# A change to a kernel

A Trainium2 kernel in Tile. Each change is traced through the code before it is run; then its result is given, and at the end why.

## The inputs

From the reference program:

~~~python
D_MODEL = 1024
BATCH = 1
SEQ = 1024
DEPTH = 1
CHUNK = 64
Q_BLOCK = 128
PLE_DIM = 256
EPS = 1e-6
MLA_HEADS = 8
QK_NOPE = 64
QK_ROPE = 32
V_HEAD = 64
Q_LORA = 256
KV_LORA = 128
MLA_WIDTH = MLA_HEADS * V_HEAD
ROPE_THETA = 10000.0
LRU_WIDTH = D_MODEL - MLA_WIDTH
LRU_BLOCKS = 8
LRU_BLOCK = LRU_WIDTH // LRU_BLOCKS
LRU_CONV = 4
LRU_C = 8.0
D_FF = 2816
FFN_CONV = 3
IN_SPLITS = (Q_LORA, Q_LORA + KV_LORA, Q_LORA + KV_LORA + QK_ROPE,
             Q_LORA + KV_LORA + QK_ROPE + LRU_WIDTH)
IN_COLS = Q_LORA + KV_LORA + QK_ROPE + 2 * LRU_WIDTH
kernel_name = 'hybrid_mla_rglru_block'
_first_inputs = setup_inputs
~~~

The reference program's inputs, by name, type and shape:

~~~text
x: float32 [1, 1024, 1024]
p: float32 [1, 1, 1024, 256]
positions: int32 [1, 1024]
g_mix: float32 [1, 1024]
w_in: float32 [1, 1024, 1440]
g_cq: float32 [1, 256]
w_uq: float32 [1, 256, 768]
g_ckv: float32 [1, 128]
w_ukv: float32 [1, 128, 1024]
g_qn: float32 [1, 96]
g_kn: float32 [1, 96]
w_lru_conv: float32 [1, 4, 512]
b_lru_conv: float32 [1, 512]
w_lru_r: float32 [1, 8, 64, 64]
b_lru_r: float32 [1, 512]
w_lru_i: float32 [1, 8, 64, 64]
b_lru_i: float32 [1, 512]
lru_lambda: float32 [1, 512]
g_attn_out: float32 [1, 512]
g_lru_out: float32 [1, 512]
w_out: float32 [1, 1024, 1024]
g_ffn: float32 [1, 1024]
w_up: float32 [1, 1024, 5632]
w_ffn_conv: float32 [1, 3, 5632]
b_ffn_conv: float32 [1, 5632]
w_down: float32 [1, 2816, 1024]
g_ple: float32 [1, 1024]
w_ple_gate: float32 [1, 1024, 1024]
b_ple_gate: float32 [1, 1024]
w_ple: float32 [1, 256, 1024]
~~~

## The kernel

This version passes the check below. Parts that the changes do not touch are left out, as marked.

~~~python
import math
import numpy as np
import concourse.bacc as bacc
import concourse.bass as bass
import concourse.tile as tile
from concourse import mybir
from concourse.bass_utils import run_bass_kernel_spmd
from concourse.masks import make_identity
F32 = mybir.dt.float32
F32R = mybir.dt.float32r
I32 = mybir.dt.int32
AF = mybir.ActivationFunctionType
ALU = mybir.AluOpType
AX = mybir.AxisListType
PSUM = bass.MemoryType.PSUM
P = 128
S = 1024
D = 1024
HALF = 512
NT = S // P
NK = D // P
EPS = 1e-6
H = 8
NOPE, ROPE, QK = 64, 32, 96
CQ, CKV = 256, 128
A1 = CQ + CKV + ROPE
# ... lines 27 to 33 stand in the diff
UNITS = 12
TURN_AT = (-14.2, -16.95, -6.2, -8.45)
PROBS_AT = (-12.7, -10.2, -9.7, -5.7, -4.45, -3.2, -5.45, -1.95)
BLOCK_AT = (-4.25, -4.12, -3.25, -1.25, -0.25, 0.0, 2.0, 2.88, 4.5, 3.5, 6.0, 6.5)
WEIGH_AT = (-2.25, -1.12, 0.25, 1.12, 1.75, 4.0, 4.5, 5.75, 6.5, 7.25, 8.0, 9.25)
EMBED_AT = (-1.0, 3.25)
MIX_AT = (4, 6, 7, 8)
INV_FREQ = [float(v) for v in 10000.0 ** (-np.arange(ROPE // 2) / (ROPE // 2))]
COLS = {}
NCOL = 0
for _name, _n in (("g_mix", NK), ("g_ffn", NK), ("g_ple", NK), ("b_gate", NK), ("cw0", 2 * NF), ("cw1", 2 * NF),
                  ("cw2", 2 * NF), ("cb", 2 * NF), ("lw0", NL), ("lw1", NL), ("lw2", NL), ("lw3", NL), ("lb", NL),
                  ("b_r", NL), ("b_i", NL), ("lam", NL), ("g_attn", NL), ("g_lru", NL), ("g_cq", 2), ("g_ckv", 1),
# ... lines 47 to 50 left out
def pieces(value, bits):
    out = []
    for b in bits:
# ... lines 54 to 56 left out
        out.append(float(np.float32(v)))
        value -= out[-1]
    return out
class Block:
    def __init__(self, tc, i, out):
        self.tc, self.nc, self.i, self.out = tc, tc.nc, i, out
    def pool(self, name, bufs, side="left", **kw):
        cm = self.tc.tile_pool(name=name, bufs=bufs, side=side, reuse_waits="tile", **kw)
        return cm, cm.__enter__()
    def close(self, cm):
        cm.__exit__(None, None, None)
    def banks(self, **tags):
        for cm in reversed(self.c_ps):
            self.close(cm)
        self.c_ps = []
        self.tags = dict(tags, st=1)
        self.ps = {"st": self.st}
        for tag in tags:
            cm, self.ps[tag] = self.pool("ps_" + tag, 1, space=PSUM)
            self.c_ps.append(cm)
    def acc(self, tag):
        return self.ps[tag].tile([P, S if tag == "big" else HALF], F32, tag=tag, name=tag, bufs=self.tags[tag])
# ... lines 79 to 87 stand in the diff
    def scaled(self, src, gain, hi, lo):
        self.nc.scalar.activation(hi, src, AF.Copy, scale=gain)
        self.nc.vector.scalar_tensor_tensor(out=lo, in0=src, scalar=gain, in1=hi.bitcast(F32), op0=ALU.mult, op1=ALU.subtract)
    def wload(self, src, pool=None, tag=None, bufs=1):
        raw = self.w.tile([P, S], F32, tag="wraw", name="wraw", bufs=3)
        self.nc.sync.dma_start(out=raw, in_=src)
        if pool is None:
            hi = self.w.tile([P, S], F32R, tag="whi", name="whi", bufs=2)
            lo = self.w.tile([P, S], F32R, tag="wlo", name="wlo", bufs=2)
        else:
            hi, lo = (pool.tile([P, S], F32R, tag=tag, name="w" + z, bufs=bufs) for z in "hl")
        self.split(raw, hi, lo)
        return hi, lo
    def three(self, w, x, kw, kx):
        wh, wl = w
        xh, xl = x
        return [(wh[kw], xh[kx]), (wh[kw], xl[kx]), (wl[kw], xh[kx])]
    def stats(self, ssum, width, s=None):
        nc = self.nc
        ps = self.acc("st")
        n = HALF // P
        for t in range(n):
            nc.tensor.matmul(ps[:, t:t + 1], lhsT=ssum[:, t * P:(t + 1) * P], rhs=self.ones, start=True, stop=True)
        ms = self.nv.tile([P, n], F32, tag="ms", name="ms", bufs=2)
        nc.vector.tensor_scalar(out=ms, in0=ps[:, :n], scalar1=1.0 / width, scalar2=EPS, op0=ALU.mult, op1=ALU.add)
# ... lines 113 to 116 left out
    def spread(self, s, tag="st"):
        nc = self.nc
        n = HALF // P
        hi, lo = (self.nv.tile([P, n], F32R, tag="s" + z, name="s" + z, bufs=2) for z in "hl")
        nc.vector.tensor_copy(hi, s)
        nc.vector.tensor_tensor(out=lo, in0=s, in1=hi.bitcast(F32), op=ALU.subtract)
        ps = self.acc(tag)
        for j, (z, t, bufs) in enumerate(((hi, "dg", 1), (lo, "sq", NTMP))):
            dg = self.n.tile([P, HALF], F32R, tag=t, name="dg", bufs=bufs)
            nc.vector.tensor_tensor(out=dg.rearrange("p (a b) -> p a b", a=n), in0=self.ident.unsqueeze(1).to_broadcast([P, n, P]),
                                    in1=z.bitcast(F32).unsqueeze(2).to_broadcast([P, n, P]), op=ALU.mult)
            nc.tensor.matmul(ps, lhsT=self.ones_r, rhs=dg, start=j == 0, stop=j == 1)
        return ps
    def build(self):
# ... lines 131 to 133 left out
        cw, self.w = self.pool("wstream", 1)
        cn, self.n = self.pool("norm", 1)
        c_st, self.st = self.pool("ps_st", 1, space=PSUM)
        self.c_ps = []
        self.banks(big=3, bc=1)
        cd, self.dr = self.pool("spill", 1, space=bass.MemoryType.DRAM)
# ... lines 140 to 143 left out
        self.ffn()
        self.ple()
        self.close(cd)
# ... lines 147 to 168 left out
    def project(self):
# ... lines 170 to 175 left out
        ps = [self.acc("big") for _ in range(first)]
        raws = [self.w.tile([P, S], F32, tag="wraw", name="wraw", bufs=3) for _ in range(first)]
        w = [[self.w.tile([P, S], F32R, tag=f"w{z}", name=f"w{z}", bufs=2) for z in ("hi", "lo")] for _ in range(first)]
# ... lines 179 to 186 left out
        ssum = self.yss = self.yp.tile([P, S], F32, name="yss")
        for k in range(NK):
            if k == 0:
                piece(0, 0, 2)
            raw = rp.tile([P, S], F32, tag="xraw", name="xraw", bufs=4)
            x.append((xp.tile([P, S], F32R, name=f"xh{k}"), xp.tile([P, S], F32R, name=f"xl{k}")))
# ... lines 193 to 203 left out
            else:
                sq = rp.tile([P, S], F32, tag="xsq", name="xsq", bufs=2)
# ... lines 206 to 209 left out
        for k, j in ((k, j) for k in range(NK) for j in range(first)):
            for n, kind in enumerate(((0, 0), (0, 1), (1, 0))):
                for h in range(2):
                    hs = slice(h * HALF, (h + 1) * HALF)
# ... lines 214 to 217 left out
        def input_scale():
            for h, t in enumerate(("bc", "st")):
                nc.scalar.copy(self.rb[:, h * HALF:(h + 1) * HALF], self.spread(rx[h], t))
        self.softplus()
        self.close(cr)
# ... lines 223 to 225 left out
        def w1a():
            for k in range(NK):
                wr = self.w.tile([P, A1], F32, tag="wraw", name="w1raw", bufs=3)
                nc.sync.dma_start(out=wr, in_=self.i["w1a"][k])
                w1.append((ap.tile([P, A1], F32R, name=f"w1h{k}"), ap.tile([P, A1], F32R, name=f"w1l{k}")))
                self.split(wr, *w1[k])
        self.lru(x, w, ps, w1a, input_scale)
        self.banks(a=3, t=2, bc=1)
        self.close(cl)
        ck, kp = self.pool("low", 1, side="right")
        uq = []
        for k in range(2):
            wr = self.w.tile([P, H * QK], F32, tag="wraw", name="uqraw", bufs=3)
            nc.sync.dma_start(out=wr, in_=self.i["w_uq"][k])
            uq.append((kp.tile([P, H * QK], F32R, name=f"uqh{k}"), kp.tile([P, H * QK], F32R, name=f"uql{k}")))
            self.scaled(wr, self.col("g_cq", k), *uq[k])
        wr = self.w.tile([P, S], F32, tag="wraw", name="ukvraw", bufs=3)
        nc.sync.dma_start(out=wr, in_=self.i["w_ukv"])
        ukv = (kp.tile([P, S], F32R, name="ukvh"), kp.tile([P, S], F32R, name="ukvl"))
        self.scaled(wr, self.col("g_ckv"), *ukv)
# ... lines 246 to 250 left out
        self.add = self.c.tile([P, NT, 2], F32, name="add")
        cT = []
        for t in range(NT):
            ps = self.acc("a")
            tt = slice(t * P, (t + 1) * P)
            rx = self.rx[:, t:t + 1]
            self.chain(ps[:, :A1], [z for k in range(NK) for z in (
# ... lines 258 to 260 left out
            sq = self.n.tile([P, HALF], F32, tag="sq", name="sqa", bufs=NTMP)
            nc.scalar.activation(sq[:, :A1], ps[:, :A1], AF.Square, scale=rx)
            for j, (a, b) in enumerate(((0, CQ), (CQ, CQ + CKV), (CQ + CKV, A1))):
                nc.vector.reduce_sum(out=self.ss[:, t, j:j + 1], in_=sq[:, a:b], axis=AX.X)
            nc.scalar.activation(self.kr[:, t, :], ps[:, CQ + CKV:A1], AF.Copy, scale=rx)
            tp = self.acc("t")
            for j in range(3):
                nc.tensor.transpose(out=tp[:, j * P:(j + 1) * P], in_=cr[:, j * P:(j + 1) * P], identity=self.ident)
            cT.append([kp.tile([P, 3, P], F32R, name=f"c{z}{t}") for z in "hl"])
            self.split(tp[:, :3 * P].rearrange("p (j q) -> p j q", j=3), *cT[t])
            if t == 3:
                self.token_scales(0)
            if t == 6:
                for h in range(2):
                    self.stats(self.yss[:, h * HALF:(h + 1) * HALF], NL * P, self.ry[:, 4 * h:4 * h + 4])
        self.token_scales(1)
        self.close(ca)
        self.close(cx)
# ... lines 279 to 285 stand in the diff
        self.v = [self.m1.tile([P, S], F32R, tag="m", name=f"v{t}", bufs=NK).rearrange("p (h d) -> p h d", h=H)
                  for t in range(NT)]
        for t in range(NT):
            self.qkv(t, cT[t], uq, ukv)
        self.close(ck)
        self.close(cy)
    def softplus(self):
        nc = self.nc
        V = nc.vector
        m = lambda n: self.c.tile([P, NL], F32, name=n)
        lam = self.par[:, COLS["lam"][0]:COLS["lam"][1]]
        al, z, den, s2, acc, sp, spn, eb = m("al"), m("z"), m("den"), m("s2"), m("lacc"), m("sp"), m("spn"), m("eb")
        V.tensor_scalar(out=al, in0=lam, scalar1=-1.0, scalar2=None, op0=ALU.mult)
        V.tensor_tensor(out=al, in0=al, in1=lam, op=ALU.min)
        V.memset(eb, math.e)
        nc.gpsimd.tensor_tensor(out=z, in0=eb, in1=al, op=ALU.pow)
        V.tensor_scalar(out=den, in0=z, scalar1=2.0, scalar2=None, op0=ALU.add)
        V.reciprocal(out=den, in_=den)
        V.tensor_tensor(out=z, in0=z, in1=den, op=ALU.mult)
        V.tensor_tensor(out=s2, in0=z, in1=z, op=ALU.mult)
        V.memset(acc, 1.0 / 17)
        for d in (15, 13, 11, 9, 7, 5, 3, 1):
            V.tensor_tensor(out=acc, in0=acc, in1=s2, op=ALU.mult)
            V.tensor_scalar(out=acc, in0=acc, scalar1=1.0 / d, scalar2=None, op0=ALU.add)
        V.tensor_tensor(out=acc, in0=acc, in1=z, op=ALU.mult)
        V.tensor_scalar(out=al, in0=lam, scalar1=-1.0, scalar2=0.0, op0=ALU.mult, op1=ALU.max)
        V.tensor_scalar(out=al, in0=al, scalar1=8.0, scalar2=None, op0=ALU.mult)
        V.scalar_tensor_tensor(out=sp, in0=acc, scalar=16.0, in1=al, op0=ALU.mult, op1=ALU.add)
        V.tensor_scalar(out=spn, in0=sp, scalar1=-1.0, scalar2=None, op0=ALU.mult)
        self.sp, self.spn = sp, spn
    def lru(self, x, ws, done, then, scale):
        nc, l = self.nc, self.l
        V = nc.vector
        L = lambda n, dt=F32: l.tile([P, S], dt, tag="L", name=n, bufs=NLRU)
        A = lambda n, dt=F32: l.tile([P, S], dt, tag="A", name=n, bufs=15 - NLRU)
        graw = self.w.tile([P, S], F32, tag="wraw", name="graw", bufs=3)
        nc.sync.dma_start(out=graw, in_=self.i["w_ri"])
        gw = (l.tile([P, S], F32R, name="gwh"), l.tile([P, S], F32R, name="gwl"))
        self.split(graw, *gw)
        self.y = []
        def product(n, between=None):
            if n >= 2 * NL:
                return
            w = ws.pop(0) if ws else self.wload(self.i["w1b"][n])
            done.append(self.acc("big"))
            for h in range(2):
                hs = slice(h * HALF, (h + 1) * HALF)
                self.chain(done[n][:, hs], [z for k in range(NK) for z in self.three(
                    w, x[k], (slice(None), slice(k * P, (k + 1) * P)), (slice(None), hs))])
                if between and h == 0:
                    between()
        def conv(c):
            if c == NL:
# ... lines 339 to 341 left out
            nc.scalar.activation(xc, u, AF.Identity, bias=self.col("lb", c), scale=self.col("lw3", c))
            for d in (1, 2, 3):
                V.scalar_tensor_tensor(out=xc[:, d:], in0=u[:, :S - d], scalar=self.col(f"lw{3 - d}", c),
# ... lines 345 to 347 left out
        def gelu_in(c):
            gl = L("gl")
# ... lines 350 to 354 left out
        for c in range(NL):
            xc, xch, xcl = nxt
            gl = gls[c]
            gates = []
            for j, b in ((0, "b_r"), (1, "b_i")):
                g = slice((2 * c + j) * P, (2 * c + j + 1) * P)
                o = L(b)
                for h in range(2):
                    hs = slice(h * HALF, (h + 1) * HALF)
# ... lines 364 to 389 left out
            self.y.append(self.dr.tile([P, 2, S], F32, name=f"y{c}"))
# ... lines 391 to 398 left out
    def rope_tables(self):
        nc, c = self.nc, self.c
        V = nc.vector
# ... lines 402 to 407 left out
        V.tensor_tensor(out=r, in0=posf.unsqueeze(2).to_broadcast(shape),
                        in1=self.row[:, 2 * ROPE:].unsqueeze(1).to_broadcast(shape), op=ALU.mult)
        n = [rp.tile(shape, F32, name=f"n{j}") for j in range(2)]
        magic = 1.5 * 2.0 ** 23
        big = 2 * math.pi * 4096
# ... lines 413 to 430 left out
        V.tensor_scalar(out=r, in0=r, scalar1=lim, scalar2=-lim, op0=ALU.min, op1=ALU.max)
        sin, cos, m = (rp.tile(shape, F32, name=z) for z in ("sin", "cos", "m"))
        V.tensor_scalar(out=m, in0=r, scalar1=-1.0, scalar2=None, op0=ALU.mult)
        V.tensor_tensor(out=m, in0=m, in1=r, op=ALU.max)
        V.tensor_scalar(out=m, in0=m, scalar1=-1.0, scalar2=math.pi / 2, op0=ALU.mult, op1=ALU.add)
# ... lines 436 to 442 left out
            Sn = self.yp.tile([P, NT, ROPE], F32, name="S" + nm)
# ... lines 444 to 451 left out
        V = nc.vector
# ... lines 453 to 455 left out
        V.tensor_scalar(out=skv, in0=self.ss[:, t, 1], scalar1=1.0 / CKV, scalar2=EPS, op0=ALU.mult, op1=ALU.add)
        nc.gpsimd.tensor_tensor(out=skv, in0=skv, in1=self.mhalf[:, t], op=ALU.pow)
        V.tensor_scalar(out=self.add[:, t, 0], in0=self.ss[:, t, 0], scalar1=EPS / CQ, scalar2=EPS * EPS, op0=ALU.mult, op1=ALU.add)
        V.tensor_scalar(out=self.add[:, t, 1], in0=self.ss[:, t, 2], scalar1=1.0 / QK, scalar2=EPS, op0=ALU.mult, op1=ALU.add)
        C, Sn = self.rope[1]
        kr, krr = self.kr[:, t, :], self.krr[:, t, :]
        tmp = self.n.tile([P, HALF], F32, tag="sq", name="krt", bufs=NTMP)[:, :NT // 2 * ROPE].rearrange("p (t d) -> p t d", d=ROPE)
        V.tensor_tensor(out=krr, in0=kr, in1=C[:, t, :], op=ALU.mult)
        V.tensor_tensor(out=tmp[:, :, :hr], in0=kr[:, :, hr:], in1=Sn[:, t, :hr], op=ALU.mult)
        V.tensor_tensor(out=tmp[:, :, hr:], in0=kr[:, :, :hr], in1=Sn[:, t, hr:], op=ALU.mult)
        V.tensor_tensor(out=krr, in0=krr, in1=tmp, op=ALU.add)
    def rsqrt(self, out, x, tmp):
        nc = self.nc
        V = nc.vector
        nc.scalar.activation(tmp, x, AF.Sqrt)
        V.reciprocal(out=out, in_=tmp)
        V.scalar_tensor_tensor(out=tmp, in0=out, scalar=-0.5, in1=out, op0=ALU.mult, op1=ALU.mult)
        V.tensor_tensor(out=tmp, in0=tmp, in1=x, op=ALU.mult)
        V.scalar_tensor_tensor(out=out, in0=tmp, scalar=1.5, in1=out, op0=ALU.add, op1=ALU.mult)
    def qkv(self, t, c, uq, ukv):
        nc, n = self.nc, self.n
        V, G = nc.vector, nc.gpsimd
# ... lines 478 to 482 left out
        for j in range(2):
# ... lines 484 to 489 left out
            sq = n.tile([P, HALF], F32, tag="sq", name="sqq", bufs=NTMP)
# ... lines 491 to 497 left out
        sq = n.tile([P, HALF], F32, tag="sq", name="sqk", bufs=NTMP)
        nc.scalar.activation(sq, pkv[0], AF.Square, scale=skv)
        V.reduce_sum(out=ms[:, 1, :], in_=sq.rearrange("p (h d) -> p h d", d=NOPE), axis=AX.X)
        V.scalar_tensor_tensor(out=ms, in0=ms, scalar=1.0 / QK, in1=self.add[:, t, :].unsqueeze(2).to_broadcast([P, 2, H]),
                               op0=ALU.mult, op1=ALU.add)
# ... lines 503 to 509 left out
        V.scalar_tensor_tensor(out=k[:, :, :NOPE], in0=pkv[0].rearrange("p (h d) -> p h d", d=NOPE), scalar=skv,
                               in1=rk.unsqueeze(2).to_broadcast([P, H, NOPE]), op0=ALU.mult, op1=ALU.mult)
        G.tensor_tensor(out=k[:, :, NOPE:], in0=bc(self.krr[:, t, :], ROPE), in1=rk.unsqueeze(2).to_broadcast([P, H, ROPE]),
                        op=ALU.mult)
        pv = pkv[1].rearrange("p (h d) -> p h d", d=64)
        nc.scalar.activation(v[:, :, :64], pv, AF.Copy, scale=skv)
        V.scalar_tensor_tensor(out=v[:, :, 64:], in0=pv, scalar=skv, in1=v[:, :, :64].bitcast(F32),
                               op0=ALU.mult, op1=ALU.subtract)
        C, Sn = self.rope[0]
        tmp = n.tile([P, HALF], F32, tag="sq", name="rot", bufs=NTMP)
        t1, t2 = (tmp[:, a * H * ROPE:(a + 1) * H * ROPE].rearrange("p (h d) -> p h d", d=ROPE) for a in range(2))
        G.tensor_tensor(out=t1, in0=q[:, :, NOPE:], in1=bc(C[:, t, :], ROPE), op=ALU.mult)
        G.tensor_tensor(out=t2[:, :, :hr], in0=q[:, :, NOPE + hr:], in1=bc(Sn[:, t, :hr], hr), op=ALU.mult)
        G.tensor_tensor(out=t2[:, :, hr:], in0=q[:, :, NOPE:NOPE + hr], in1=bc(Sn[:, t, hr:], hr), op=ALU.mult)
        G.tensor_tensor(out=q[:, :, NOPE:], in0=t1, in1=t2, op=ALU.add)
    def attention(self):
        nc = self.nc
        V = nc.vector
# ... lines 528 to 530 left out
        V.tensor_tensor(out=ksc, in0=self.col("g_qn"), in1=self.col("g_kn"), op=ALU.mult)
        V.tensor_scalar(out=ksc, in0=ksc, scalar1=float(QK ** -0.5), scalar2=None, op0=ALU.mult)
        self.at = [atp.tile([P, S], F32, name=f"at{c}") for c in range(NL)]
        self.banks(p0=1, p1=1, p2=1, big=2)
# ... lines 535 to 541 left out
        mask = self.w.tile([P, S], F32, tag="wraw", name="mask", bufs=3)
# ... lines 543 to 545 left out
        mask = self.w.tile([P, S], F32, tag="wraw", name="mask", bufs=3)
# ... lines 547 to 550 left out
        self.pr, self.pt, self.o, self.ssum, self.rs = {}, {}, {}, {}, {}
# ... lines 552 to 560 left out
        for at, f, args in zip(MIX_AT, (self.mix_attn, self.mix_attn, self.mix_lru, self.mix_attn), ((0, 0), (1, 0), (0,), (2, 0))):
# ... lines 562 to 565 left out
        for _, f, args in sorted(jobs, key=lambda j: j[0]):
# ... lines 567 to 580 left out
    def turn(self, h, what, g):
        nc, tp = self.nc, self.tp
        ps = self.turned()
        src = self.q if what == "q" else self.k
        for j in range(4):
            nc.tensor.transpose(out=ps[:QK, j * P:(j + 1) * P], in_=src[4 * g + j][:, h, :], identity=self.ident)
        if what == "q":
            self.qT[h, g] = self.qb[g]
            self.split(ps[:QK, :], *(z[:QK] for z in self.qT[h, g]))
        else:
            self.kT[h] = self.kb[h % 2]
            hs = slice(g * HALF, (g + 1) * HALF)
            self.scaled(ps[:QK, :], self.ksc[:QK], *(z[:QK, hs] for z in self.kT[h]))
    def probs(self, h, qt):
        nc = self.nc
        V = nc.vector
# ... lines 597 to 601 left out
        sc = self.acc("big").rearrange("p (a b) -> p a b", a=2)[:, :np_, :w]
        for a in range(np_):
            ks = slice(a * w, (a + 1) * w)
            self.chain(sc[:, a, :], [(q[0], kT[0][:, ks]), (q[0][:QK], kT[1][:, ks]), (q[1], kT[0][:QK, ks])])
        st = self.nv.tile([P, 3], F32, tag="st", name="st", bufs=6)
        pr = self.tp.tile([P, HALF * np_], F32, tag=f"pr{np_}", name="pr", bufs=4)
        pv = pr[:, :kend].rearrange("p (a b) -> p a b", a=np_)
        V.tensor_scalar(out=pv, in0=sc, scalar1=self.nrq[:, qt, h:h + 1], scalar2=None, op0=ALU.mult, op1=ALU.min,
                        accum_out=st[:, 0:1])
        nc.scalar.activation(pv, pv, AF.Exp, bias=st[:, 0:1], scale=-1.0, accum_out=st[:, 1:2])
        V.reciprocal(out=st[:, 2:3], in_=st[:, 1:2])
        nc.gpsimd.tensor_scalar(out=pr[:, :kend], in0=pr[:, :kend], scalar1=st[:, 2:3], scalar2=1.0, op0=ALU.mult, op1=ALU.mult)
        self.pr[h, qt] = pr
    def turn_probs(self, h, g, kt):
        nc = self.nc
        j0 = max(0, kt - 4 * g)
        ps = self.turned()
# ... lines 619 to 624 left out
        self.split(ps[:, a:], ph[:, a:], pl[:, a:])
        self.pt[h, g, kt] = a, ph, pl
    def weigh(self, h, g, kt):
        nc = self.nc
        if kt == 4 * g + 3:
            self.rot.append(self.obank)
            self.obank = self.rot.pop(0)
            self.o[g] = self.acc(self.obank)
        o = self.o[g]
        a, ph, pl = self.pt.pop((h, g, kt))
        for n, x in enumerate((ph, pl)):
            nc.tensor.matmul(o[:, a:], lhsT=self.v[kt][:, h, :], rhs=x[:, a:], start=kt == 4 * g + 3 and n == 0,
                             stop=kt == 0 and n == 1, skip_group_check=True)
        if kt == 0:
            b = slice(64 * (h % 2), 64 * (h % 2) + 64)
            oc, om = (self.tp.tile([P, HALF], F32, tag=z, name=z, bufs=1) for z in ("oc", "om"))
            nc.scalar.copy(oc, o)
            nc.sync.dma_start(out=om[b], in_=oc[64 - b.start:128 - b.start])
            nc.gpsimd.tensor_tensor(out=self.at[h // 2][b, g * HALF:(g + 1) * HALF], in0=oc[b], in1=om[b], op=ALU.add)
    def mix(self):
        nc = self.nc
        self.banks(at=3, lru=3, bc=1)
# ... lines 647 to 655 stand in the diff
            nc.scalar.copy(rl[h], self.spread(self.ry[:, 4 * h:4 * h + 4], "bc"))
        for h in range(2):
            hs = slice(h * HALF, (h + 1) * HALF)
            for k in range(NK):
                nc.sync.dma_start(out=self.x1[k][h], in_=self.i["xT"][k][:, hs])
            if h == 0:
                self.load_wout(range(WOUT_EARLY, NK))
            part = lambda c, ks: [z for k in ks for z in self.three(
                ws[c], mx[k][h], (slice(None), slice(k * P, (k + 1) * P)), slice(None))]
            at = []
            for c in range(NK + 2):
                if c < NK:
                    ps = self.acc("lru")
                    self.chain(ps, part(c, range(NL, NK)))
                    V.tensor_tensor(out=ps, in0=ps, in1=rl[h], op=ALU.mult)
                    V.tensor_tensor(out=self.x1[c][h], in0=ps, in1=self.x1[c][h], op=ALU.add)
                    at.append(self.acc("at"))
                    self.chain(at[c], part(c, range(NL)))
                if c == 1:
                    self.measure("at", h, NL * P)
                if c == 2:
                    self.scale("at", h)
# ... lines 678 to 692 stand in the diff
        for c in cs:
            wr = self.w.tile([P, S], F32, tag="wraw", name="woraw", bufs=3)
            self.nc.sync.dma_start(out=wr, in_=self.i["w_out"][c])
            self.wo.append((self.wop.tile([P, S], F32R, name=f"woh{c}"), self.wop.tile([P, S], F32R, name=f"wol{c}")))
            self.split(wr, *self.wo[c])
    def pair(self, h):
        m = self.m[h].tile([P, S], F32R, tag="m", name="m", bufs=NK)
        return m[:, :HALF], m[:, HALF:]
    def mix_lru(self, h):
        for c in range(NL):
            m = self.m[h].tile([P, S], F32R, tag="m", name="m", bufs=NK)
            self.nc.sync.dma_start(out=m.bitcast(F32).rearrange("p (j t) -> p j t", j=2),
                                   in_=self.y[c][:, :, h * HALF:(h + 1) * HALF])
            self.mx[NL + c][h] = m[:, :HALF], m[:, HALF:]
    def mix_attn(self, c, h):
        x = self.at[c][:, h * HALF:(h + 1) * HALF]
        self.mx[c][h] = self.pair(h)
        self.scaled(x, self.col("g_attn", c), *self.mx[c][h])
        self.square(("at", h), c, x)
    def square(self, key, k, x, pool=False):
        nc = self.nc
        if k == 0:
            sq = self.n.tile([P, HALF], F32, tag="ssum", name="ssum", bufs=2)
        else:
            sq = self.n.tile([P, HALF], F32, tag="sq", name="sq", bufs=NTMP)
        nc.scalar.activation(sq, x, AF.Square)
        if k == 0:
# ... lines 720 to 803 stand in the diff
        ps = self.turned()
        self.chain(ps, [q for k in range(2) for q in self.three(self.we, self.pp[k], (slice(None), slice(k * P, (k + 1) * P)),
                                                                (slice(None), hs))])
        o = self.w.tile([P, HALF], F32, tag="wraw", name="eo", bufs=3)
        nc.scalar.copy(o, ps)
        nc.sync.dma_start(out=self.e[c][:, hs], in_=o)
    def ple(self):
# ... lines 811 to 839 stand in the diff
        self.close(self.c_ff)
        self.close(self.c_x1)
        self.close(self.c_m0)
        self.close(self.c_ew)
        self.close(self.c_m1)
def block_kernel(tc, i, out):
    Block(tc, i, out).build()
def layout(x, p, positions, g_mix, w_in, g_cq, w_uq, g_ckv, w_ukv, g_qn, g_kn, w_lru_conv, b_lru_conv, w_lru_r, b_lru_r,
           w_lru_i, b_lru_i, lru_lambda, g_attn_out, g_lru_out, w_out, g_ffn, w_up, w_ffn_conv, b_ffn_conv, w_down, g_ple,
           w_ple_gate, b_ple_gate, w_ple):
    c = np.ascontiguousarray
    f32 = np.float32
    def cols(a):
        return np.asarray(a).reshape(-1, P).T
# ... lines 854 to 861 left out
    for name, v in (("g_mix", g_mix), ("g_ffn", g_ffn), ("g_ple", g_ple), ("b_gate", b_ple_gate), ("cb", b_ffn_conv),
# ... lines 863 to 865 left out
    for j in range(3):
        setc(f"cw{j}", cols(w_ffn_conv[0][j]))
# ... lines 868 to 880 left out
    w_ri = np.zeros((P, NL, 2, P), f32)
    for j, w in enumerate((w_lru_r, w_lru_i)):
        w = np.asarray(w[0])
        for b in range(2 * NL):
            a = 64 * (b % 2)
            w_ri[a:a + 64, b // 2, j, a:a + 64] = w[b]
    up = blocks(w_up[0])
    up = c(up.reshape(2, NF, P, D).transpose(1, 0, 2, 3).reshape(2 * NF, P, D))
    return {
        "xT": c(np.asarray(x[0]).T.reshape(NK, P, S)),
        "pT": c(np.asarray(p[0, 0]).T.reshape(2, P, S)),
        "pos": c(np.asarray(positions[0]).reshape(NT, P).T),
        "par": par, "row": c(row), "mask": mask,
        "w1a": c(w_in[:, :A1].reshape(NK, P, A1)), "w1b": w1b, "w_ri": w_ri.reshape(P, S),
        "w_uq": c(np.asarray(w_uq[0]).reshape(2, P, H * QK)), "w_ukv": c(ukv),
        "w_out": blocks(w_out[0]), "w_up": up, "w_down": c(np.asarray(w_down[0]).reshape(NF, P, D)),
        "w_gate": blocks(w_ple_gate[0]), "w_ple": blocks(w_ple[0]),
# ... lines 898 to 908 left out
~~~

## The check

Each version is built for the chip and then run in the instruction-level simulator with its race detector on. The run must end, and the outputs must be finite and agree with the reference within bounds. A version can fail by a data race, a semaphore race, a deadlock, NaN or inf, wrong values, a read of memory that it has not written, or a refusal by the build. The simulator fills memory that was never written with NaN and refuses most reads of bytes that still belong to an earlier tile. Tile gives a tile its slot at its first write; tiles of one tag take their slots in the order in which the code first writes them, while other ready work may be reordered; a deadlock over slots is found when the kernel is built.

## Change 1, to the kernel above

~~~diff
--- before.py
+++ after.py
@@ -27,7 +27,6 @@
 NL = 4
 FF = 2816
 NF = FF // P
-GROUP = 2
 NTMP = 4
 NLRU = 13
 WOUT_EARLY = 5
@@ -79,9 +78,9 @@
     def col(self, name, j=0, rows=P):
         a = COLS[name][0] + j
         return self.par[:rows, a:a + 1]
-    def chain(self, out, terms, start=True, stop=True):
+    def chain(self, out, terms, start=True, stop=True, **kw):
         for n, (w, x) in enumerate(terms):
-            self.nc.tensor.matmul(out, lhsT=w, rhs=x, start=start and n == 0, stop=stop and n == len(terms) - 1)
+            self.nc.tensor.matmul(out, lhsT=w, rhs=x, start=start and n == 0, stop=stop and n == len(terms) - 1, **kw)
     def split(self, src, hi, lo, pool=False):
         self.nc.scalar.copy(hi, src)
         (self.nc.gpsimd if pool else self.nc.vector).tensor_tensor(out=lo, in0=src, in1=hi.bitcast(F32), op=ALU.subtract)
@@ -279,7 +278,6 @@
         self.banks(q=3, kv=4)
         self.c_m1, self.m1 = self.pool("m1", 1)
         self.c_ew, self.ew = self.pool("ew", 1)
-        self.ew.tile([P, 512], F32, name="pad1")
         self.c_qk, qkp = self.pool("qk", 1)
         self.q = [qkp.tile([P, H, QK], F32, name=f"q{t}") for t in range(NT)]
         self.k = [qkp.tile([P, H, QK], F32, name=f"k{t}") for t in range(NT)]
@@ -647,9 +645,10 @@
         self.c_x1, x1p = self.pool("x1", 1)
         self.x1 = [[x1p.tile([P, HALF], F32, name=f"x1_{k}{h}") for h in range(2)] for k in range(NK)]
         self.r1 = x1p.tile([P, S], F32, name="r1")
+        self.xs = [self.dr.tile([P, S], F32, name=f"xs{k}") for k in range(NK)]
         mx, ws, V = self.mx, self.wo, nc.vector
         self.mix_lru(1)
-        self.h = [[None] * 2 for _ in range(NK)]
+        self.open_up()
         rl = [None] * 2
         for h in range(2):
             rl[h] = self.wop.tile([P, HALF], F32, name=f"rl{h}")
@@ -678,15 +677,26 @@
                     if h == 0:
                         for k in range(NL):
                             self.mix_attn(k, 1)
-                if h == 1 and c == 4:
-                    self.measure("x1", 0, D)
-                if h == 1 and c == 5:
-                    self.scale("x1", 0)
                 if c >= 2:
-                    o = at[c - 2]
+                    o, x = at[c - 2], self.x1[c - 2][h]
                     V.tensor_tensor(out=o, in0=o, in1=self.r1[:, hs], op=ALU.mult)
-                    V.tensor_tensor(out=self.x1[c - 2][h], in0=o, in1=self.x1[c - 2][h], op=ALU.add)
-            self.gained(h, "g_ffn", "x1")
+                    V.tensor_tensor(out=x, in0=o, in1=x, op=ALU.add)
+                    nc.sync.dma_start(out=self.xs[c - 2][:, hs], in_=x)
+                    self.square(("x1", h), c - 2, x)
+                if h == 1:
+                    if c == 2:
+                        self.measure("x1", 0, D)
+                        for z, u in ((0, 0), (1, 0), (0, 1)):
+                            self.fetch(u, z)
+                    if c == 3:
+                        self.scale("x1", 0)
+                    if 4 <= c < 8:
+                        for k in (c - 4, c):
+                            self.normed(k, 0)
+                            self.operand(("B21" if k >= NL else "B11", k % NL), self.x1[k][0], self.m[0])
+                            self.finish_operand()
+                        self.weights(c - 4)
+                        self.finish_weights(c - 4)
         self.close(self.c_wo)
         self.close(self.c_at)
     def load_wout(self, cs):
@@ -720,84 +730,303 @@
             self.ssum[key] = sq
         else:
             (nc.gpsimd if pool else nc.vector).tensor_tensor(out=self.ssum[key], in0=self.ssum[key], in1=sq, op=ALU.add)
-    def gained(self, h, gain, key, pool=False):
-        nc = self.nc
-        for k in range(NK):
-            self.h[k][h] = self.pair(h)
-            self.scaled(self.x1[k][h], self.col(gain, k), *self.h[k][h])
-            self.square((key, h), k, self.x1[k][h], pool)
+    def gained(self, k, h, gain, key, pool=False):
+        self.h[k][h] = self.pair(h)
+        self.scaled(self.x1[k][h], self.col(gain, k), *self.h[k][h])
+        self.square((key, h), k, self.x1[k][h], pool)
     def measure(self, what, h, width):
         self.rs[what, h] = self.stats(self.ssum.pop((what, h)), width)
     def scale(self, what, h):
         self.nc.scalar.copy(self.r1[:, h * HALF:(h + 1) * HALF], self.spread(self.rs.pop((what, h))))
+    def open_up(self):
+        self.order = [(0, 1), (0, 2), (1, 1), (1, 2), (2, 1)] + [(u, p) for p in (5, 6, 7, 3, 4) for u in range(2)]
+        for u in range(2, NF):
+            self.order += [(u, p) for p in (1, 5, 6, 2, 7, 3, 4) if (u, p) not in self.order]
+        self.raw, self.B, self.A, self.S, self.bank, self.kept, self.U = {}, {}, {}, {}, {}, {}, {}
+        self.epilogue, self.half_done = [], None
+        self.g = [self.dr.tile([P, S], F32, name=f"g{j}") for j in range(NF)]
+    def fetch(self, u, z):
+        if u >= NF:
+            return
+        if u % 2 and z:
+            r = self.up.tile([P, S], F32, tag="raw", name="raw", bufs=1)
+        else:
+            r = self.w.tile([P, S], F32, tag="wraw", name="wraw", bufs=3)
+        self.nc.sync.dma_start(out=r, in_=self.i["w_up"][2 * u + z])
+        self.raw[u, z] = r
+    def normed(self, k, h):
+        x = self.x1[k][h]
+        self.nc.vector.scalar_tensor_tensor(out=x, in0=x, scalar=self.col("g_ffn", k), in1=self.r1[:, h * HALF:(h + 1) * HALF],
+                                            op0=ALU.mult, op1=ALU.mult)
+    def operand(self, key, src, pool, tag="m", bufs=NK):
+        t = pool.tile([P, S], F32R, tag=tag, name="B", bufs=bufs)
+        self.B[key] = t[:, :HALF], t[:, HALF:]
+        self.nc.scalar.copy(t[:, :HALF], src)
+        self.finish_operand()
+        self.half_done = key, src
+    def finish_operand(self):
+        if self.half_done:
+            key, src = self.half_done
+            hi, lo = self.B[key]
+            self.nc.vector.tensor_tensor(out=lo, in0=src, in1=hi.bitcast(F32), op=ALU.subtract)
+            self.half_done = None
+    def weights(self, i):
+        if i >= len(self.order):
+            return
+        u, p = self.order[i]
+        V = self.nc.vector
+        a = lambda z, k: self.raw[u, z][:, k * HALF:(k + 1) * HALF]
+        S_ = lambda t: self.up.tile([P, HALF], F32, tag=t, name=t, bufs=2)
+        if (u, p) == (2, 1):
+            src = self.n.tile([P, HALF], F32, tag="ssum", name="a2", bufs=2)
+            self.nc.sync.dma_start(out=src, in_=self.i["w_up"][2 * u][:, :HALF])
+        elif p in (1, 2, 4):
+            src = a(p // 4, (p + 1) % 2 if p < 4 else 1)
+        elif p == 5:
+            src = self.S[u, 1] = S_("s")
+            V.tensor_tensor(out=src, in0=a(1, 0), in1=a(1, 1), op=ALU.add)
+        elif p == 6:
+            src = self.S[u, 2] = S_("s2")
+            V.tensor_tensor(out=src, in0=self.S.pop((u, 1)), in1=a(0, 0), op=ALU.subtract)
+        elif p == 7:
+            src = S_("s")
+            V.tensor_tensor(out=src, in0=a(0, 0), in1=a(1, 0), op=ALU.subtract)
+        elif p == 3:
+            src = S_("s")
+            V.tensor_tensor(out=src, in0=a(0, 1), in1=self.S.pop((u, 2)), op=ALU.subtract)
+        if i % 6 < 4:
+            t = self.w.tile([P, S], F32R, tag=("whi", "wlo")[i % 2], name="A", bufs=2)
+        else:
+            t = self.up.tile([P, S], F32R, tag="A", name="A", bufs=2)
+        self.A[i] = src, t[:, :HALF], t[:, HALF:]
+        self.nc.scalar.copy(t[:, :HALF], src)
+        if p == 3 and u != 1:
+            self.fetch(u + 2, 0)
+    def finish_weights(self, i):
+        if i >= len(self.order):
+            return
+        src, hi, lo = self.A[i]
+        self.nc.vector.tensor_tensor(out=lo, in0=src, in1=hi.bitcast(F32), op=ALU.subtract)
+        u, p = self.order[i]
+        if p == 4:
+            self.fetch(u + 2, 1)
+            if u == 0:
+                self.fetch(3, 0)
+    def product(self, i):
+        u, p = self.order[i]
+        b = {2: 1, 5: 3, 3: 3}.get(p, 2)
+        if p in (1, 2, 5):
+            self.bank[u, b] = self.acc(f"b{b}")
+        _, hi, lo = self.A.pop(i)
+        x = {1: "B11", 2: "B21", 3: "B22", 4: "T4", 5: "T1", 6: "T2", 7: "T3"}[p]
+        self.chain(self.bank[u, b], [q for k in range(NL) for q in self.three(
+            (hi, lo), self.B[x, k], (slice(None), slice(k * P, (k + 1) * P)), slice(None))],
+            start=p in (1, 2, 5), skip_group_check=True)
+    def keep(self, u, b, pool, tag, bufs):
+        t = pool.tile([P, HALF], F32, tag=tag, name="keep", bufs=bufs)
+        self.nc.scalar.copy(t, self.bank[u, b])
+        return t
+    def out_tile(self, u, z):
+        if (u, z) not in self.U:
+            self.U[u, z] = self.fp.tile([P, S], F32, tag=f"U{z}", name=f"U{z}", bufs=2)
+        return self.U[u, z]
+    def sums(self, u, p):
+        V = self.nc.vector
+        if p == 1:
+            self.kept[u, 1] = self.keep(u, 2, self.ew, "ew", 3)
+        elif p == 5:
+            self.kept[u, 5] = self.keep(u, 3, self.n, "sq", NTMP)
+        elif p == 6:
+            self.kept[u, 6] = self.keep(u, 2, self.n, "sq", NTMP)
+        elif p == 2:
+            V.tensor_tensor(out=self.out_tile(u, 0)[:, :HALF], in0=self.bank.pop((u, 1)), in1=self.kept.pop((u, 1)), op=ALU.add)
+        elif p == 7:
+            V.tensor_tensor(out=self.out_tile(u, 1)[:, HALF:], in0=self.bank[u, 2], in1=self.kept.pop((u, 5)), op=ALU.add)
+        elif p == 3:
+            V.tensor_tensor(out=self.out_tile(u, 0)[:, HALF:], in0=self.bank.pop((u, 3)), in1=self.kept.pop((u, 6)), op=ALU.add)
+        elif p == 4:
+            self.nc.scalar.copy(self.out_tile(u, 1)[:, :HALF], self.bank.pop((u, 2)))
+            self.epilogue += [(u, n) for n in range(5)]
+    def finish_unit(self):
+        nc = self.nc
+        V = nc.vector
+        u, n = self.epilogue.pop(0)
+        tap = lambda z, d: V.scalar_tensor_tensor(
+            out=self.u[u, z][:, d:], in0=self.U[u, z][:, :S - d], scalar=self.col(f"cw{2 - d}", z * NF + u),
+            in1=self.u[u, z][:, d:], op0=ALU.mult, op1=ALU.add)
+        if n < 2:
+            t = self.u[u, n] = self.fp.tile([P, S], F32, tag=f"u{n}", name=f"u{n}", bufs=2)
+            nc.scalar.activation(t, self.U[u, n], AF.Identity, bias=self.col("cb", n * NF + u), scale=self.col("cw2", n * NF + u))
+        if n < 4:
+            tap(n // 2, n % 2 + 1)
+        if n == 3:
+            nc.scalar.activation(self.u[u, 0], self.u[u, 0], AF.Gelu_apprx_tanh)
+        if n == 4:
+            y = self.u[u, 1]
+            V.tensor_tensor(out=y, in0=self.u[u, 0], in1=y, op=ALU.mult)
+            nc.sync.dma_start(out=self.g[u], in_=y)
     def ffn(self):
         nc = self.nc
         V = nc.vector
-        self.banks(sm=3, big=2)
-        cf, fp = self.pool("ffn", 1, side="right")
-        G, Wd = [], []
-        def down(h, G, Wd, last=False):
+        self.banks(b1=2, b2=3, b3=2)
+        cu, self.up = self.pool("up", 1, side="right")
+        self.u = {}
+        x1, m1 = self.x1, self.m[1]
+        raw = self.up.tile([P, S], F32, tag="raw", name="raw", bufs=1)
+        nc.sync.dma_start(out=raw, in_=self.i["w_up"][3])
+        self.raw[1, 1] = raw
+        W, W2, M = self.weights, self.finish_weights, self.product
+        def run(i):
+            M(i)
+            if self.order[i][1] != 2:
+                self.sums(*self.order[i])
+        def T(n, k):
+            lo, hi = x1[k], x1[k + NL]
+            sub = lambda out, a, b: V.tensor_tensor(out=out, in0=a, in1=b, op=ALU.subtract)
+            if n == 1:
+                self.normed(k, 1)
+                sub(lo[0], lo[1], lo[0])
+                self.operand(("T1", k), lo[0], m1)
+            elif n == 2:
+                self.normed(k + NL, 1)
+                self.finish_operand()
+                sub(lo[0], hi[1], lo[0])
+                self.operand(("T2", k), lo[0], m1)
+            elif n == 3:
+                sub(lo[1], hi[1], lo[1])
+                self.operand(("T3", k), lo[1], self.up, "B", 3 * NL)
+            elif n == 5:
+                self.operand(("B22", k), hi[1], self.up, "B", 3 * NL)
+            elif n == 4:
+                sub(hi[0], hi[0], lo[0])
+                self.operand(("T4", k), hi[0], self.up, "B", 3 * NL)
+        run(0)
+        W(4)
+        W(5)
+        self.measure("x1", 1, D)
+        W2(4)
+        W2(5)
+        run(1)
+        W(6)
+        W2(6)
+        self.scale("x1", 1)
+        W(7)
+        run(2)
+        run(3)
+        T(1, 0)
+        T(1, 1)
+        W2(7)
+        T(1, 2)
+        T(1, 3)
+        run(4)
+        W(8)
+        T(2, 0)
+        W2(8)
+        run(5)
+        T(2, 1)
+        T(2, 2)
+        run(6)
+        T(2, 3)
+        W(9)
+        T(3, 0)
+        W2(9)
+        W(10)
+        T(3, 1)
+        W2(10)
+        run(7)
+        T(3, 2)
+        T(3, 3)
+        W(11)
+        T(5, 0)
+        T(5, 1)
+        W2(11)
+        W(12)
+        T(5, 2)
+        T(5, 3)
+        W2(12)
+        run(8)
+        W(13)
+        W(14)
+        for k in range(NL):
+            T(4, k)
+        self.finish_operand()
+        W2(13)
+        W2(14)
+        self.close(self.c_x1)
+        cf, self.fp = self.pool("ffn", 1)
+        n1 = n2 = 15
+        last = len(self.order) - 1
+        for i in range(9, last + 1):
+            while n1 <= i + 4:
+                W(n1)
+                n1 += 1
+            while n2 <= i + 3:
+                W2(n2)
+                n2 += 1
+            M(i)
+            u, p = self.order[i]
+            self.sums(u, p)
+            if (u, p) == (1, 7):
+                for z in range(2):
+                    self.sums(z, 2)
+            if self.epilogue and (p not in (2, 3) or len(self.epilogue) > 5):
+                self.finish_unit()
+            if i == last - 3:
+                self.start_down()
+        while self.epilogue:
+            self.finish_unit()
+        self.close(cu)
+        self.close(cf)
+        self.down()
+    def start_down(self):
+        self.dw, self.dg = {}, {}
+        for n in range(2):
+            self.load_down(n)
+    def load_down(self, n):
+        h, j = divmod(n, NF)
+        if h == 2:
+            return
+        g = self.n.tile([P, HALF], F32, tag="sq", name="graw", bufs=NTMP)
+        self.nc.sync.dma_start(out=g, in_=self.g[j][:, h * HALF:(h + 1) * HALF])
+        self.dw[n] = self.wload(self.i["w_down"][j])
+        self.dg[n] = self.pair(1)
+        self.split(g, *self.dg[n])
+    def down(self):
+        nc = self.nc
+        V = nc.vector
+        self.banks(dn=7)
+        cg, gp = self.pool("gate", 1, side="right")
+        self.c_x1, x1p = self.pool("x1", 1)
+        self.x1 = [[x1p.tile([P, HALF], F32, name=f"x1_{k}{h}") for h in range(2)] for k in range(NK)]
+        self.r1 = x1p.tile([P, S], F32, name="r1")
+        self.h = [[None] * 2 for _ in range(NK)]
+        self.wg = []
+        for h in range(2):
             hs = slice(h * HALF, (h + 1) * HALF)
+            ps = [self.acc("dn" if c < 7 else "st") for c in range(NK)]
+            for j in range(NF):
+                n = h * NF + j
+                self.load_down(n + 2)
+                if j % 2 and j // 2 < NK:
+                    nc.sync.dma_start(out=self.x1[j // 2][h], in_=self.xs[j // 2][:, hs])
+                if h and j % 2 and j // 2 < NK:
+                    self.wg.append(self.wload(self.i["w_gate"][j // 2], gp, f"wg{j // 2}", 2))
+                w, g = self.dw.pop(n), self.dg.pop(n)
+                for c in range(NK):
+                    self.chain(ps[c], self.three(w, g, (slice(None), slice(c * P, (c + 1) * P)), slice(None)),
+                               start=j == 0, stop=j == NF - 1, skip_group_check=True)
+                    if j == NF - 1:
+                        V.tensor_tensor(out=self.x1[c][h], in0=ps[c], in1=self.x1[c][h], op=ALU.add)
             for c in range(NK):
-                if last and c % 3 == 1:
-                    pair = self.acc("big")
-                if last and c % 3:
-                    ps = pair[:, (c % 3 - 1) * HALF:c % 3 * HALF]
-                else:
-                    ps = self.acc("sm")
-                self.chain(ps, [q for a in range(len(G)) for q in self.three(
-                    Wd[a], G[a], (slice(None), slice(c * P, (c + 1) * P)), (slice(None), hs))])
-                V.tensor_tensor(out=self.x1[c][h], in0=ps, in1=self.x1[c][h], op=ALU.add)
-        late = None
-        for j in range(NF):
-            br = []
-            for z in range(2):
-                cj = z * NF + j
-                w = self.wload(self.i["w_up"][2 * j + z])
-                ps = self.acc("big")
-                for h in range(2):
-                    self.chain(ps[:, h * HALF:(h + 1) * HALF], [q for k in range(NK) for q in self.three(
-                        w, self.h[k][h], (slice(None), slice(k * P, (k + 1) * P)), slice(None))])
-                    if j == 0 and z == 0:
-                        if h == 0:
-                            self.measure("x1", 1, D)
-                        else:
-                            self.scale("x1", 1)
-                if late and z == 0 and j < NF - 1:
-                    for h in range(2):
-                        down(h, *late)
-                    late = None
-                V.tensor_tensor(out=ps, in0=ps, in1=self.r1, op=ALU.mult)
-                u = fp.tile([P, S], F32, tag=f"u{z}", name=f"u{z}", bufs=2)
-                nc.scalar.activation(u, ps, AF.Identity, bias=self.col("cb", cj), scale=self.col("cw2", cj))
-                for d in (1, 2):
-                    V.scalar_tensor_tensor(out=u[:, d:], in0=ps[:, :S - d], scalar=self.col(f"cw{2 - d}", cj),
-                                           in1=u[:, d:], op0=ALU.mult, op1=ALU.add)
-                br.append(u)
-            nc.scalar.activation(br[0], br[0], AF.Gelu_apprx_tanh)
-            V.tensor_tensor(out=br[1], in0=br[0], in1=br[1], op=ALU.mult)
-            g = (fp.tile([P, S], F32R, tag="gh", name="gh", bufs=4), fp.tile([P, S], F32R, tag="gl", name="gl", bufs=4))
-            self.split(br[1], *g)
-            if j < NF - 1:
-                wd = self.wload(self.i["w_down"][j], fp, "wd", 4)
-            else:
-                wd = self.wload(self.i["w_down"][j])
-            G.append(g)
-            Wd.append(wd)
-            if len(G) == GROUP or j == 0:
-                late, G, Wd = (G, Wd), [], []
-        down(0, *late, True)
-        down(0, G, Wd, True)
-        self.gained(0, "g_ple", "x2", pool=True)
-        down(1, late[0] + G, late[1] + Wd, True)
-        self.gained(1, "g_ple", "x2", pool=True)
-        self.c_ff, self.fp = cf, fp
+                self.gained(c, h, "g_ple", "x2", pool=True)
+        self.c_ff = cg
     def embed(self, c, h):
         nc = self.nc
         if h == 0:
             r = self.w.tile([P, 2 * P], F32, tag="wraw", name="praw", bufs=3)
             nc.sync.dma_start(out=r, in_=self.i["w_ple"][c])
-            self.we = [self.ew.tile([P, 2 * P], F32R, tag="e" + z, name="e" + z, bufs=2) for z in "hl"]
+            we = self.ew.tile([P, HALF], F32R, tag="ew", name="ew", bufs=3)
+            self.we = we[:, :2 * P], we[:, 2 * P:]
             self.split(r, *self.we, pool=True)
             self.e.append(self.dr.tile([P, S], F32, name=f"e{c}"))
         hs = slice(h * HALF, (h + 1) * HALF)
@@ -811,29 +1040,27 @@
         nc = self.nc
         V = nc.vector
         self.banks(gt=7)
-        ws, es, wait = [], [], []
+        ws, es, wait = self.wg, {}, []
         scaled = 0
-        for n, (_, h, c) in enumerate(sorted((c + h / 2, h, c) for c in range(NK) for h in range(2))):
-            if c == len(ws):
-                ws.append(self.wload(self.i["w_gate"][c]))
-                es.append(self.fp.tile([P, S], F32, tag=f"u{c % 2}", name="e", bufs=2))
-                nc.sync.dma_start(out=es[c], in_=self.e[c])
+        for n, (h, c) in enumerate((h, c) for h in range(2) for c in range(NK)):
+            es[h, c] = self.w.tile([P, HALF], F32, tag=("whi", "wlo")[c % 2], name="e", bufs=2)
+            nc.sync.dma_start(out=es[h, c], in_=self.e[c][:, h * HALF:(h + 1) * HALF])
             cuts = (0, HALF) if n < 2 * NK - 1 else (0, HALF // 2, HALF)
             for a, b in zip(cuts, cuts[1:]):
                 ps = self.acc("gt")[:, :b - a]
                 self.chain(ps, [q for k in range(NK) for q in self.three(
                     ws[c], self.h[k][h], (slice(None), slice(k * P, (k + 1) * P)), (slice(None), slice(a, b)))])
                 wait.append((h, c, slice(h * HALF + a, h * HALF + b), ps))
+            if n in (0, 3):
+                self.measure("x2", n // 3, D)
             if n in (1, 4):
-                self.measure("x2", n // 4, D)
-            if n in (2, 5):
-                self.scale("x2", n // 4)
+                self.scale("x2", n // 3)
                 scaled += 1
             for h, c, z, ps in [x for x in wait if x[0] < scaled]:
                 g = self.n.tile([P, HALF], F32, tag="sq", name="gate", bufs=NTMP)[:, :z.stop - z.start]
                 V.tensor_tensor(out=g, in0=ps, in1=self.r1[:, z], op=ALU.mult)
                 nc.scalar.activation(g, g, AF.Sigmoid, bias=self.col("b_gate", c))
-                V.tensor_tensor(out=g, in0=g, in1=es[c][:, z], op=ALU.mult)
+                V.tensor_tensor(out=g, in0=g, in1=es[h, c][:, z.start - h * HALF:z.stop - h * HALF], op=ALU.mult)
                 V.tensor_tensor(out=g, in0=g, in1=self.x1[c][h][:, z.start - h * HALF:z.stop - h * HALF], op=ALU.add)
                 nc.sync.dma_start(out=self.out[c][:, z], in_=g)
             wait = [x for x in wait if x[0] >= scaled]
~~~

### Trace

1. Hunks in order.
- `GROUP` removed; `chain` passes `**kw`; `pad1` leaves pool `ew`.
- `mix`: DRAM tiles `xs[k]`; `open_up()` replaces `self.h`.
- `mix` loop: spill to `xs`, `square`, and at h=1 `fetch`, `normed`, `operand` (tag `m` of `self.m[0]`), `weights` (tags `whi`, `wlo`).
- New Strassen up-projection: PSUM b1=2, b2=3, b3=2; pool `up` with `raw`(1), `s`(2), `s2`(2), `A`(2), `B`(12); tags `ew`(3), `sq`(4), `ssum`(2); pool `ffn` with `U0`, `U1`, `u0`, `u1`; DRAM `g`.
- `down`: dn=7 plus `st`, pools `gate`, new `x1`.
- `embed`: tag `ew`. `ple`: `self.wg`, `es` on `whi`/`wlo`.

2. Does `self.up` exist in `mix`? `fetch` gets (0,0), (1,0), (0,1); `u % 2 and z` is false for all three, so `wraw` is used. `weights(0..3)` has p=1,2 and `i % 6 < 4`, so only `self.w` is touched. No missing name.

3. Do `wraw` slots block `mix`? All three are held from c=2 at h=1; `load_wout` ran at h=0. A[0..3] fill `whi` and `wlo`, two each, read by `run(0..3)`, which need only B11 and B21.

4. Tag `m` of `self.m[0]`, 8 slots, held `mx[k][0]`. Their last readers are the h=0 chains, so B11 and B21 get the 8 slots. `mix_attn(k, 1)` and `mix_lru(1)` use `self.m[1]`, which T1 and T2 take after `mix` ends. `x1[k][0]` is final after h=0; the `xs` DMA reads it before `normed` overwrites it, an edge Tile tracks. `self.r1[:, :HALF]` is rewritten by `scale("x1", 0)` at c=3, while h=1 reads the upper half. `ssum` slots: ("x1",0) is popped at c=2 before ("x1",1) is squared; the ("at",1) sum is measured at c=1. The life of ("at",·) sums begins partly in lines left out.

5. Algebra. Rows z, columns K halves: A11=a(0,0), A12=a(0,1), A21=a(1,0), A22=a(1,1). p=1: a(0,0); p=2: a(0,1); p=4: a(1,1). S1=A21+A22, S2=S1−A11, S3=A11−A21, S4=A12−S2. T1=B12−B11, T2=B22−T1, T3=B22−B12, T4=`hi[0]-lo[0]`=B21−T2, the negated Winograd T4. Bank 2: P1, +P6, +P7, +P4'. Bank 3: P5, +P3. C11=P2+P1. C22=(P1+P6+P7)+P5. C12=(P5+P3)+(P1+P6). C21=P1+P6+P7−A22(T2−B21). All four match Winograd, with p=3 pairing S4 with B22. `T(3,k)` overwrites `lo[1]` after its last use, and `operand` finishes the previous low part before any overwrite; `T(2,k)` calls `finish_operand()` first.

6. Order list: 0 (0,1), 1 (0,2), 2 (1,1), 3 (1,2), 4 (2,1), 5 (0,5), 6 (1,5), 7 (0,6), 8 (1,6), 9 (0,7), 10 (1,7), 11 (0,3), 12 (1,3), 13 (0,4), 14 (1,4), then u=2: 5,6,2,7,3,4 at 15..20. b2 holds units 0,1,2; b1 holds 0,1; b3 holds 0,1. `ew` holds three kept P1. All counts fit. (2,5) at i=15 needs b3, freed by `sums(0,3)` at 11. (3,1) at 21 needs b2, freed at 13.

7. `wraw` rotation: (0,0),(1,0),(0,1); then (2,0) at W(11), (2,1) and (3,0) at W2(13). (2,0) needs one slot free: last read of (0,0) is W(9), so it is free. (2,1) follows (1,0), last read W(10); (3,0) follows (0,1), last read W2(13). `raw`: (1,1) is last read at W2(14), which then fetches (3,1). Later, unit u's p=3 fetches (u+2,0), needing a slot while (u,0),(u,1),(u+1,0) live for even u. W(u,3) itself reads a(0,1) of (u,0) just before, so the slot frees. For odd u: live (u,0),(u+1,0),(u+1,1), the same. No cycle.

8. Tags `s`, `s2`. W(5), W(6) take both `s`; W(7) and W(8) read them into `s2`, with W2(5), W2(6) already issued. W(9) and W(10) reuse `s`; W(11) comes after W2(9), W(12) after W2(10). Steady state: W(i+4) precedes W2(i+3). `s` users p=5,7,3: p=3 reuses the p=5 slot, long finished; the next p=5 reuses the p=7 slot. Closed. `ssum` tile `a2` at W(4): ("x1",1) holds one slot, the other is free.

9. A slots: pattern whi, wlo, whi, wlo, A, A gives six in flight. W(6) after run(0), W(7) after run(1), W(8) after run(2). W(12) uses `whi`, last held by 8? Sequence of `whi`: 0,2,6,8,12,14; W(12) needs 6 done (run(6) issued). W(14) needs 8: `run(8)` precedes it. `wlo`: 7,9,13,15; W(13) needs 7, done; W(15) needs 9.

10. First loop trip, i=9: `n1 <= 13` is false; W(15) is issued at i=11, after M(9). Steady state issues W(i+4) needing M(i−2). Closed.

11. `sq` slots (4). Kept 5 and 6 for units 0,1 take all four at run(5..8). `sums(0,7)` frees one; nothing else asks before. Steady state holds two. `start_down` at i=last−3; unit 21 ends with p=2,7,3,4 at last−3..last, so kept(21,5) and kept(21,6) are live, and two `graw` tiles fill the remaining two. It fits exactly.

12. `start_down` against `whi`/`wlo`. Length: 15+6+19·7=154, last=153. At i=150, W up to 153 was issued (W(153) at i=149). 150%6=0 `whi`, 151 `wlo`, 152 `whi`, 153 `wlo`. After M(150), `load_down(0)` takes `whi` (freed by M(150)) and `wlo`, which waits for M(151). Its VectorE subtract is followed by `load_down(1)`, whose `whi` waits for M(152) and `wlo` for M(153). M(151..153) need only W2 results, all issued by i=150, and banks 2 and 3 already held. They do depend on WAR: M(153) writes bank 2 after `sums(21,7)` reads it on VectorE, issued later than the blocked `wlo` write. That `sums` writes `U1`, a different tag, and Tile may reorder other ready work, so no cycle forms. `self.pair(1)` needs an `m1` slot: T1 was last read at (21,5), already issued. `wraw`: (21,0) live, two free.

13. PSUM flags: each tile is a full bank, `start` only on p=1,2,5; mid-group reads are ordered by Tile. The Trainium skill, "PSUM — Partial Sum Buffer", allows a synchronised read inside an accumulation group. `down` uses 7+1 banks; `stats` is not called while `st` is held.

14. `down` slots: `load_down(n+2)` with two `whi` slots waits for chain n, issued later but independent. `gained` fills `self.m[h]`; at h=1 the `dg` tiles are released by then. `ple`: h=0 scaled at n=1; h=1 at n=4. `es` tiles are read within two trips.

15. Space per partition in `ffn`: `up` = 4+4+4+8+48=68 KiB, wstream 28, m pools 64, `ew` 6, norm about 14, `x1` 36: 216 KiB before constants, against about 208 usable per the Trainium skill, "SBUF — State Buffer". Recount: `x1` 16×2+4=36; norm `sq` 8, `ssum` 4, `dg` 2; m0 32, m1 32; `wraw` 12, `whi`/`wlo` 16. In bytes 68+28+64+6+14+36=216 KiB=221184 B. That exceeds 208 KiB (212992 B) but not 224 KiB active. Check against the passing code: old `ffn` pool u 16, gh/gl 32, wd 16 = 64, with `ew` 4+2: 64+28+64+6+14+36=212 KiB passes. So the limit lies above 212 plus constants, and the new total is 4 KiB more. `down`: `gate` 64 replaces `up`, 212 again. After `x1` closes, `ffn` takes 32, giving 212. `up` also coexists earlier: `cu` opens after `c_wo`, `c_at` close. Constant pools lie in lines left out.

16. Weighing. Algebra and slot cycles close. The open point is the 216 KiB peak, 4 KiB over the passing kernel's total in `ffn`, with the margin unseen; the reuse of `ssum`, `ew` and `sq` slots shows it was packed to fit. The riskiest access is `start_down` taking `wlo` held until M(153), closed by `W2` having been issued through 153 beforehand. Strassen rounding stays near fp32 through the hi/lo split. The forecast is a pass, with refusal for space next.

Verdict before the run: it passes the check (chance of passing: 57 in 100).

### Result

The version passed the check. It also gave the right result on a Trainium2 chip.

## Why change 1 passed

A near version deadlocked:

~~~text
DeadlockException: Deadlock detected!
Tile wl_9279 (needed by I-9281, InstTensorTensor from kernel.py::86) is waiting for a slot of tag 'wg0' of pool 'gate' (bufs=1); all of that tag's slots are held by wh_9278.
Tile wl_9356 (needed by I-9358, InstTensorTensor from kernel.py::86) is waiting for a slot of tag 'wg1' of pool 'gate' (bufs=1); all of that tag's slots are held by wh_9355.
Tile wraw_9462 (needed by I-9463, InstDMACopy from kernel.py::92) is waiting for a slot of tag 'wraw' (without tag= or offset=, a tile's tag is its name) of pool 'wstream' (bufs=3); all of that tag's slots are held by wraw_9276, wraw_9353, wraw_9430.
[cut]
~~~

From that version to this one:

~~~diff
--- before.py
+++ after.py
@@ -1011,5 +1011,5 @@
                     nc.sync.dma_start(out=self.x1[j // 2][h], in_=self.xs[j // 2][:, hs])
                 if h and j % 2 and j // 2 < NK:
-                    self.wg.append(self.wload(self.i["w_gate"][j // 2], gp, f"wg{j // 2}"))
+                    self.wg.append(self.wload(self.i["w_gate"][j // 2], gp, f"wg{j // 2}", 2))
                 w, g = self.dw.pop(n), self.dg.pop(n)
                 for c in range(NK):
~~~

The tightest place is the preload of the gate weights in `down`. Given a pool, `wload` builds both halves under one tag: `pool.tile([P, S], F32R, tag=tag, name="w" + z, bufs=bufs) for z in "hl"`, with default `bufs=1`. The rule comes from the check's text and the message: a tile gets its slot at its first write and waits while the tag's slots are held. Here `wh` stays live until `ple`, whose chains read `wh` and `wl` together through `three`. Each `wg` tag therefore needs two slots, and the trailing `2` in `self.wload(self.i["w_gate"][j // 2], gp, f"wg{j // 2}", 2)` supplies them: 8 tags × 2 × 4 KiB = 64 KiB per partition.

The near version omitted that `2`. The scalar copy in `split` gave `wh_9278` the only `wg0` slot, so the subtract I-9281 waited for a slot for `wl_9279`. The readers that would release `wh_9278` need `wl_9279`, which closes the cycle; `wg1` repeats it. Each blocked subtract also has a `wraw` tile to read, so `wraw_9276`, `wraw_9353` and `wraw_9430` are likely held for that reason, leaving I-9463 without a slot. In `ffn` and `ple` the kernel before the change was protected by `"wd", 4` on its pooled call and by separate `whi`/`wlo` tags otherwise.

The trace in hindsight. The outcome was right, but no step checked the shared `wg` tag; step 15 only counted `gate` as 64. Steps 5 and 12 carried the forecast.

Step 4, "popped at c=2 before ("x1",1) is squared": `square` comes first, so both sums are live in the two `ssum` slots.
Step 7, "last read of (0,0) is W(9)": it is W(11), through `a(0, 1)`. "(1,0), last read W(10)": it is W(12). "`wraw` rotation: (0,0),(1,0),(0,1)": the loop's pairs are `z, u`, so `fetch(u, z)` is called in the order (0,0), (0,1), (1,0).
Step 12, "(21,0) live": its last read, W(152), was issued at i=148.

The build settles the space doubt: the counted 216 KiB fitted, above the roughly 208 usable that the Trainium skill, "SBUF — State Buffer", gives; the reason is not printed. Steps 4 and 15 rested partly on left-out lines.

To carry over. When a change calls a helper that allocates a hi/lo pair under one tag, count the tiles of that tag that a later instruction needs live together, and compare the count with the `bufs` the call really passes, default included.
